# A change to a kernel

A Trainium2 kernel in Tile. Each change is traced through the code before it is run; then its result is given, and at the end why.

## The inputs

From the reference program:

~~~python
D_MODEL = 1024
BATCH = 1
SEQ = 1024
DEPTH = 1
DEC_BATCH = 8
DEC_SEQ = 8
PAST_LEN = 8192
PAGE_SIZE = 128
N_HEADS_A = 4
HEAD_K = 128
HEAD_V = 128
QK_W = N_HEADS_A * HEAD_K
WIDTH_A = N_HEADS_A * HEAD_V
QKV_W = 2 * QK_W + WIDTH_A
CONV_W = 4
CHUNK = 64
POOL_WINDOWS = (2, 4, 8, 16)
N_POOL_GROUPS = 4
POOL_GROUP = 128
WIDTH_B = N_POOL_GROUPS * POOL_GROUP
POOL_HIST = 15
D_FF = 4 * D_MODEL
EPS = 1e-6
IN_SPLITS = (QK_W, QK_W, WIDTH_A, WIDTH_A, N_HEADS_A, N_HEADS_A, WIDTH_B, D_MODEL, D_MODEL)
IN_W = 2 * QK_W + 2 * WIDTH_A + 2 * N_HEADS_A + WIDTH_B + 2 * D_MODEL
kernel_name = 'hybrid_gdn_pool_decoder_step'
_drawn_inputs = setup_inputs
def setup_inputs(seed: int = 0) -> dict:
    key = jax.random.key(seed)
    ks = jax.random.split(key, 24)
    f32 = jnp.float32
    def nrm(k, shape, scale):
        return jax.random.normal(k, shape, f32) * scale
    dt = jnp.exp(jax.random.uniform(ks[8], (DEPTH, N_HEADS_A), f32, math.log(1e-3), math.log(1e-1)))
    return {
        'x_prompt': nrm(ks[0], (BATCH, SEQ, D_MODEL), 1.0),
        'x_sample': nrm(ks[1], (DEC_BATCH, DEC_SEQ, D_MODEL), 1.0),
        'state_conv': nrm(ks[2], (DEPTH, DEC_BATCH, CONV_W - 1, QKV_W), 1.0),
        'state_pool': nrm(ks[3], (DEPTH, DEC_BATCH, POOL_HIST, WIDTH_B), 1.0),
        'state_ssm': nrm(ks[4], (DEPTH, DEC_BATCH, N_HEADS_A, HEAD_K, HEAD_V), 0.5),
        'w_in': nrm(ks[5], (DEPTH, D_MODEL, IN_W), D_MODEL ** -0.5),
        'w_conv': nrm(ks[6], (DEPTH, CONV_W, QKV_W), CONV_W ** -0.5),
        'a_log': jnp.log(jax.random.uniform(ks[7], (DEPTH, N_HEADS_A), f32, 1.0, 16.0)),
        'dt_bias': dt + jnp.log(-jnp.expm1(-dt)),
        'w_onorm': 1.0 + nrm(ks[9], (DEPTH, HEAD_V), 0.02),
        'w_pool_mix': nrm(ks[10], (DEPTH, N_POOL_GROUPS, POOL_GROUP, POOL_GROUP), POOL_GROUP ** -0.5),
        'pool_scale': 1.0 + nrm(ks[11], (DEPTH, WIDTH_B), 0.02),
        'w_a_out': nrm(ks[12], (DEPTH, WIDTH_A, D_MODEL), WIDTH_A ** -0.5),
        'w_b_out': nrm(ks[13], (DEPTH, WIDTH_B, D_MODEL), WIDTH_B ** -0.5),
        'w_o': nrm(ks[14], (DEPTH, D_MODEL, D_MODEL), D_MODEL ** -0.5),
        'g_attn': 1.0 + nrm(ks[15], (DEPTH, D_MODEL), 0.02),
        'g_mlp': 1.0 + nrm(ks[16], (DEPTH, D_MODEL), 0.02),
        'w_up': nrm(ks[17], (DEPTH, D_MODEL, D_FF), D_MODEL ** -0.5),
        'w_down': nrm(ks[18], (DEPTH, D_FF, D_MODEL), D_FF ** -0.5),
        'g_final': 1.0 + nrm(ks[19], (D_MODEL,), 0.02),
    }
def setup_inputs(seed=0):
    import zlib
    import numpy as np
    out = dict(_drawn_inputs(seed))
    spreads = {}
    factors = {'w_onorm': 8.0, 'pool_scale': 6.136, 'g_mlp': 3.396, 'g_final': 2.846}
    for name, (base, spread) in spreads.items():
        noise = np.random.default_rng([zlib.crc32(name.encode()), seed]).standard_normal(out[name].shape)
        drawn = base * np.exp(spread * noise) if base else spread * noise
        out[name] = jnp.asarray(drawn.astype(out[name].dtype))
    for name, factor in factors.items():
        out[name] = (out[name] * factor).astype(out[name].dtype)
    return out
~~~

## The kernel

This version passes the check below. Parts that the changes do not touch are left out, as marked.

~~~python
# ... lines 1 to 4 stand in the diff
import concourse.tile as tile
from concourse import mybir
F32 = mybir.dt.float32
F32R = mybir.dt.float32r
BF16 = mybir.dt.bfloat16
I32 = mybir.dt.int32
AF = mybir.ActivationFunctionType
ALU = mybir.AluOpType
PSUM = bass.MemoryType.PSUM
DRAM = bass.MemoryType.DRAM
P = 128
D = 1024
KD = D // P
NT = 1088
# ... lines 19 to 23 left out
EPS = 1e-6
WINS = (2, 4, 8, 16)
HIST = 15
CT, CB = 544, 272
G, ORDER = 8, (0, 3, 2, 1, 4, 5, 6)
# ... lines 29 to 34 left out
C_CNT = 1160
C_W = 1186
C_ID = C_W
def constants():
# ... lines 39 to 53 left out
    at = C_CNT
    for w in WINS:
        c[:, at:at + w - 1] = 1.0 / np.arange(1, w, dtype=np.float32)[None, :]
        at += w - 1
    return c
class Builder:
# ... lines 60 to 62 left out
    def name(self, s):
        self.n += 1
        return f"{s}_{self.n}"
    def tr(self, out, in_, k=P):
        self.nc.tensor.transpose(out=out, in_=in_, identity=self.ident[0:k, 0:k])
    def rsqrt(self, x, cols):
        v = self.nc.vector
        y = self.sm.tile([P, cols], F32, name=self.name("rs"), tag=f"rs{cols}", bufs=4)
        t = self.sm.tile([P, cols], F32, name=self.name("rt"), tag=f"rt{cols}", bufs=2)
        v.tensor_scalar(out=y.bitcast(I32), in0=x.bitcast(I32), scalar1=-0.5, scalar2=MAGIC,
                        op0=ALU.mult, op1=ALU.add)
        for _ in range(3):
            v.tensor_mul(t, y, y)
            v.scalar_tensor_tensor(out=t, in0=t, scalar=-0.5, in1=x, op0=ALU.mult, op1=ALU.mult)
            v.scalar_tensor_tensor(out=y, in0=t, scalar=1.5, in1=y, op0=ALU.add, op1=ALU.mult)
        return y
    def rsqrt1(self, y, s, scale, eps):
        v = self.nc.vector
        x, z, t = (self.sm.tile([P, 1], F32, name=self.name("r1"), tag=f"r1{i}", bufs=3)[0:s.shape[0], :] for i in range(3))
        v.tensor_scalar(out=x, in0=s, scalar1=scale, scalar2=eps, op0=ALU.mult, op1=ALU.add)
        v.tensor_scalar(out=y.bitcast(I32), in0=x.bitcast(I32), scalar1=-0.5, scalar2=MAGIC,
                        op0=ALU.mult, op1=ALU.add)
        v.tensor_scalar(out=z, in0=x, scalar1=-0.5, scalar2=None, op0=ALU.mult)
        for _ in range(3):
            v.scalar_tensor_tensor(out=t, in0=y, scalar=z, in1=y, op0=ALU.mult, op1=ALU.mult)
            v.scalar_tensor_tensor(out=y, in0=t, scalar=1.5, in1=y, op0=ALU.add, op1=ALU.mult)
# ... lines 89 to 97 left out
    def weights(self, src, kb, hi=None, lo=None, raw=None, pool=None, early=False):
# ... lines 99 to 101 left out
        if pool:
            hi, lo = self.big(F32R), self.big(F32R)
        elif hi is None:
            hi, lo = self.wtile("wh"), self.wtile("wl")
        hi, lo = hi[:, 0:D], lo[:, 0:D]
# ... lines 107 to 112 left out
    def wtile(self, tag):
# ... lines 114 to 116 left out
        return self.wp.tile([P, D], F32R, name=self.name(tag), tag=tag, bufs=2)
    def mm3(self, ps, wh, wl, xh, xl, first, last):
        mm = self.nc.tensor.matmul
        mm(ps, lhsT=wh, rhs=xh, start=first, stop=False)
        mm(ps, lhsT=wh, rhs=xl, start=False, stop=False)
        mm(ps, lhsT=wl, rhs=xh, start=False, stop=last)
# ... lines 123 to 130 left out
        ps = self.psmm()
# ... lines 132 to 139 left out
    def drain(self, steps):
        while True:
            try:
                next(steps)
            except StopIteration as e:
                return e.value
    def pump(self, pe, side=0):
        for q, ns in ((self.side, side), (self.bulk, pe)):
# ... lines 148 to 155 left out
    def finish_until(self, q, name):
        while any(n == name for n, _ in q):
# ... lines 158 to 162 left out
    def build(self):
        tc, nc = self.tc, self.nc
        with ExitStack() as ctx, ExitStack() as ctx2:
            self.cp = ctx.enter_context(tc.tile_pool(name="cp", bufs=1))
            self.sm = ctx.enter_context(tc.tile_pool(name="sm", bufs=1))
            self.wp = ctx.enter_context(tc.tile_pool(name="wp", bufs=1))
            self.st = ctx.enter_context(tc.tile_pool(name="st", bufs=1))
            self.dp = ctx.enter_context(tc.tile_pool(name="dp", bufs=1, space=DRAM))
            ctxp = ctx.enter_context(ExitStack())
            self.pm = ctxp.enter_context(tc.tile_pool(name="pm", bufs=1, space=PSUM))
            ctxh = ctx.enter_context(ExitStack())
            self.cq = ctxh.enter_context(tc.tile_pool(name="cq", bufs=1))
            self.hp = ctxh.enter_context(tc.tile_pool(name="hp", bufs=1))
            self.xT_d = self.dp.tile([KD, P, NT], F32, name="xT_d")
            self.x1_d = self.dp.tile([KD, P, NT], F32, name="x1_d")
            self.F_d = self.dp.tile([16, 7, P, CT], F32, name="F_d")
            self.on_d = self.dp.tile([H, P, NT], F32, name="on_d")
            self.ta_d = self.dp.tile([KD, P, NT], F32, name="ta_d")
            self.tb_d = self.dp.tile([KD, P, NT], F32, name="tb_d")
            self.tz_d = self.dp.tile([H, P, NT], F32, name="tz_d")
# ... lines 183 to 187 left out
            self.bulk, self.side, self.due = deque(), deque(), {}
            rp = ctx2.enter_context(tc.tile_pool(name="rp", bufs=1, reuse_waits="tile"))
            self.rp = rp
            with tc.tile_pool(name="p0", bufs=1, reuse_waits="tile") as self.p0:
                self.start()
            with tc.tile_pool(name="g", bufs=1, reuse_waits="tile") as self.g:
                cuts = (0,) + (2, 5, 9, 18)
                for h in range(H):
                    self.bulk.extend(("gate", self.gate(*f)) for f in fills[cuts[h]:cuts[h + 1]])
                    if h < H - 1:
                        self.bulk.append((h + 1, self.head(h + 1)))
# ... lines 199 to 203 left out
                for h in range(H):
                    self.finish_until(self.bulk, h)
                    self.finish_until(self.side, (h, 1))
                    qkv = self.qkv
                    self.pump(500, 0)
                    prep = self.prepare(h, qkv)
                    self.chain(h, *qkv[0:2], prep)
                while self.bulk or self.side:
# ... lines 212 to 241 stand in the diff
        nc, a = self.nc, self.a
        warm = self.p0.tile([P, 1], F32, name="warm")
        nc.vector.memset(warm, 0.0)
        nc.scalar.activation(out=warm, in_=warm, func=AF.Exp)
        self.xt, raws = [], []
# ... lines 247 to 250 left out
        for t in range(NCH):
            rows = P if t < 8 else 64
            x = self.p0.tile([P, D], F32, name=self.name("x"), tag="x", bufs=9)
            src = a["x_prompt"][0, t * P:(t + 1) * P, :] if t < 8 else a["x_sample"].rearrange("b t d -> (b t) d")
            nc.sync.dma_start(out=x[0:rows, :], in_=src)
            self.xt.append(x)
            for i in {2: (0, 1, 2)}.get(t, ()):
                raw = self.p0.tile([P, D], F32, name=self.name("raw"), tag="raw", bufs=3)
                nc.sync.dma_start(out=raw.rearrange("p (k c) -> p k c", k=KD),
                                  in_=self.w_in(i * 512).rearrange("(k p) c -> p k c", p=P))
                raws.append(raw)
        ps = self.psch()
        self.tr(ps[:, 0:8], vec[0:8, :], 8)
# ... lines 264 to 266 left out
        self.ss = self.sm.tile([P, NCH], F32, name="ss1")
        extra = [self.wp.tile([P, D], F32R, name=f"w{i}", tag="wr", bufs=2) for i in range(2)]
        self.first = [self.weights(None, KD, raw=raws[0], early=True), self.weights(None, KD, raw=raws[1], early=True),
                      self.weights(None, KD, raw=raws[2], hi=extra[0], lo=extra[1], early=True)]
        self.stats = [self.stats1(0)]
        self.norm1(0)
        self.bulk.append((0, self.head0(0)))
        for tb in range(1, 3):
            self.norm1(tb)
            self.finish_until(self.bulk, 0)
            self.bulk.append((0, self.head0(tb)))
        self.setup()
        self.finish_until(self.bulk, 0)
    def setup(self):
# ... lines 281 to 283 left out
        vec = self.p0.tile([P, D], F32, name="vecb", tag="x", bufs=9)[:, 0:P]
# ... lines 285 to 288 left out
        ps = self.psch()
        self.tr(ps[:, 0:61], vec[0:61, :], 61)
# ... lines 291 to 299 left out
        sc = [self.p0.tile([P, D], F32, name=f"sc{i}", tag="x", bufs=9) for i in range(2)]
# ... lines 301 to 303 left out
        sp = self.p0.tile([P, D], F32, name="sp", tag="x", bufs=9)[:, 0:512]
        nc.sync.dma_start(out=sp[0:120, :], in_=a["state_pool"].rearrange("o b t c -> (o b t) c"))
        self.scT = self.cq.tile([P, 12, 24], F32, name="scT")
        ps = self.psch()
        for m in range(12):
            self.tr(ps[:, m * 24:(m + 1) * 24], sc[m // 6][0:24, m % 6 * P:(m % 6 + 1) * P], 24)
        nc.vector.tensor_copy(self.scT.rearrange("p m t -> p (m t)"), ps[:, 0:288])
        self.spT = self.cq.tile([P, 4, 120], F32, name="spT")
        ps = self.psch()
        for m in range(4):
            self.tr(ps[:, m * 120:(m + 1) * 120], sp[0:120, m * P:(m + 1) * P], 120)
        nc.vector.tensor_copy(self.spT.rearrange("p m t -> p (m t)"), ps[:, 0:480])
        zero = self.p0.tile([P, D], F32, name="zero", tag="x", bufs=9)[:, 0:512]
# ... lines 317 to 323 left out
    def stats1(self, tb):
        nc, ss = self.nc, self.ss
        n = TBS[tb][1]
        tiles = self.tiles1(tb)
        rstd = self.sm.tile([P, 3], F32, name=self.name("rstd"), tag="rs3", bufs=4)
        for j, (t, rows) in enumerate(tiles):
            junk = self.p0.tile([P, D], BF16, name=self.name("junk"), tag="junk", bufs=1)
            nc.scalar.activation(out=junk[0:rows, :], in_=self.xt[t][0:rows, :], func=AF.Square,
                                 accum_out=ss[0:rows, t:t + 1])
            self.rsqrt1(rstd[0:rows, j:j + 1], ss[0:rows, t:t + 1], 1.0 / D, EPS)
        psr = self.psch()
        for j, (t, rows) in enumerate(tiles):
            self.tr(psr[:, j * P:j * P + rows], rstd[0:rows, j:j + 1].broadcast_to([rows, P]), rows)
        rbc = self.p0.tile([P, 384], F32, name=self.name("rbc"), tag="rbc", bufs=2)
        nc.scalar.copy(out=rbc[:, 0:n], in_=psr[:, 0:n])
        return rbc
    def norm1(self, tb):
        nc = self.nc
        t0, n = TBS[tb]
        tiles = self.tiles1(tb)
        hi = self.hp.tile([P, KD, n], F32R, name=self.name("hi"), tag=f"hi{tb}", bufs=1)
        lo = self.hp.tile([P, KD, n], F32R, name=self.name("lo"), tag=f"lo{tb}", bufs=1)
        self.act.append((hi, lo))
        rbc = self.stats[tb]
        for k in range(KD):
# ... lines 349 to 357 left out
            if k % 4 == 0:
                xs = self.p0.tile([P, 4, 384], F32, name=self.name("xs"), tag="xs", bufs=2)
# ... lines 360 to 369 left out
    def gates(self):
        nc, a, v = self.nc, self.a, self.nc.vector
        A = self.g.tile([P, 512], F32, name="ga_", tag="o", bufs=2)
        B = self.g.tile([P, 512], F32, name="gb_", tag="o", bufs=2)
# ... lines 374 to 378 left out
        nc.scalar.copy(out=w[:, :, 0:8], in_=raw)
# ... lines 380 to 388 left out
        ps = self.pstr()
        for c in range(NCH):
            rows = P if c < 8 else 64
# ... lines 392 to 429 left out
        ps = self.psch()
# ... lines 431 to 443 left out
        ps = self.psch()
# ... lines 445 to 451 left out
        ps = self.psch()
# ... lines 453 to 457 left out
    def projected(self, m, tag, w):
        R = self.rp.tile([P, 1115], F32, name=self.name("R"), tag=tag, bufs=2)
# ... lines 460 to 463 left out
    def keep(self, state, tb, ps):
        nc = self.nc
        _, R, Rs = state
# ... lines 467 to 533 left out
    def prepare(self, h, qkv):
# ... lines 535 to 538 left out
        rows = lambda t, w: t[0:P * 512].rearrange("(p c) -> p c", c=512)[:, 0:w]
# ... lines 540 to 573 left out
        for _ in zip(*grow):
            self.pump(600, 600)
        return out
    def gt(self, tag, nb, bufs=2):
# ... lines 578 to 583 left out
        ps = self.pstr()
# ... lines 585 to 589 left out
    def products(self, h, qT, kT, c0, nb):
# ... lines 591 to 597 left out
        sq = self.sm.tile([P, 2, nb], F32, name=self.name("sqk"), tag=f"sqk{nb}", bufs=2)
# ... lines 599 to 606 left out
        def squares(src, which):
# ... lines 608 to 610 left out
            for i in range(nb):
                junk = g.tile([P, P], BF16, name=self.name("jk"), tag="jk", bufs=1)
# ... lines 613 to 615 left out
        ps = squares(kT, 1)
# ... lines 617 to 640 left out
    def grow(self, N, T, U):
# ... lines 642 to 648 left out
        Z = self.gt("Z", nb)
        ps = self.pstr()
# ... lines 651 to 655 left out
        ps = self.pstr()
# ... lines 657 to 661 left out
        Z = self.gt("Z", nb)
        ps = self.pstr()
# ... lines 664 to 670 left out
        ps = self.pstr()
# ... lines 672 to 682 left out
        Z = self.gt("Z", nb)
        ps = self.pstr()
# ... lines 685 to 687 left out
        nc.scalar.copy(out=Z[64:P, 0:256], in_=ps[64:P, 0:256])
        yield
        ps = self.pstr()
# ... lines 691 to 695 left out
    def chain(self, h, qT, kT, prep):
# ... lines 697 to 701 left out
        S = None
        for r in prep[0:2]:
            c0, nb, kd, vs, qk, U, br2, rq = (r[k] for k in ("c0", "nb", "kd", "vs", "qk", "U", "br2", "rq"))
            o = g.tile([P, 512], F32, name=self.name("o"), tag="o", bufs=2)
            for i in range(nb):
# ... lines 707 to 734 left out
                S = Sn
# ... lines 736 to 746 left out
    def small(self, tag, bufs=2):
# ... lines 748 to 760 left out
        ps = self.pstr()
# ... lines 762 to 802 left out
    def normed(self, h, c0, nb, o, rq):
        nc, v, g = self.nc, self.nc.vector, self.g
        so = self.sm.tile([P, nb], F32, name=self.name("so"), tag=f"so{nb}", bufs=2)
        for i in range(nb):
            junk = g.tile([P, P], BF16, name=self.name("jo"), tag="jo", bufs=1)
# ... lines 808 to 817 left out
        ps = self.pstr()
# ... lines 819 to 848 left out
    def pool_branch(self):
# ... lines 850 to 861 left out
        for gi, win in reversed(list(enumerate(WINS))):
            cnt = C_CNT + sum(WINS[:gi]) - gi
            w = self.weights(self.w_in(2056 + gi * P), KD)
            A, B = self.big(), self.big()
# ... lines 866 to 869 left out
            for tb, (t0, n) in enumerate(TBS):
                ps = self.gemm(w, 0, self.hT, tb)
                np_ = min(n, NP - t0)
                nc.scalar.copy(out=A[:, HIST + t0:HIST + t0 + np_], in_=ps[:, 0:np_])
                if np_ < n:
                    nc.scalar.copy(out=As[:, :, HIST:23], in_=ps[:, np_:n].rearrange("p (b t) -> p b t", t=8))
                tick()
            nc.gpsimd.tensor_copy(pt[:, gi, 0:15], A[:, NP:NP + 15])
            nc.gpsimd.tensor_copy(pt[:, gi, 15:79].rearrange("p (b t) -> p b t", t=8), As[:, :, HIST:23])
            L = HIST + NP
            src, srcs, step = A, As, 1
            other, others = B, Bs
            Cc = self.big() if win > 2 else None
            Cs = self.mx.tile([P, 8, 23], F32, name=self.name("Cs"), tag="As", bufs=4) if win > 2 else None
            while step < win:
                lo = 2 * step - 1
                v.tensor_tensor(out=other[:, lo:L], in0=src[:, lo:L], in1=src[:, lo - step:L - step], op=ALU.add)
                v.tensor_tensor(out=others[:, :, lo:23], in0=srcs[:, :, lo:23], in1=srcs[:, :, lo - step:23 - step],
                                op=ALU.add)
                if src is A:
                    src, srcs, other, others = other, others, Cc, Cs
                else:
                    src, srcs, other, others = other, others, src, srcs
                step *= 2
            pl = self.big()
            v.scalar_tensor_tensor(out=pl[:, win - 1:NP], in0=src[:, HIST + win - 1:L], scalar=1.0 / win,
                                   in1=A[:, HIST + win - 1:L], op0=ALU.mult, op1=ALU.subtract)
            v.tensor_tensor(out=pl[:, 0:win - 1], in0=src[:, HIST:HIST + win - 1], in1=C[:, cnt:cnt + win - 1],
                            op=ALU.mult)
            v.tensor_tensor(out=pl[:, 0:win - 1], in0=pl[:, 0:win - 1], in1=A[:, HIST:HIST + win - 1],
                            op=ALU.subtract)
            v.scalar_tensor_tensor(out=pl[:, NP:NT].rearrange("p (b t) -> p b t", t=8), in0=srcs[:, :, HIST:23],
                                   scalar=1.0 / win, in1=As[:, :, HIST:23], op0=ALU.mult, op1=ALU.subtract)
            pend.append((ticks + 3, self.pool_mix(gi, wm, pl)))
# ... lines 904 to 906 left out
        for f in self.rest:
            for i, _ in enumerate(f):
# ... lines 909 to 912 left out
        t = self.big()
        ps = self.psch()
        for gi in range(4):
            self.tr(ps[0:79, gi * P:(gi + 1) * P], pt[:, gi, :])
# ... lines 917 to 920 left out
    def pool_mix(self, gi, wm, pl):
        nc, v = self.nc, self.nc.vector
        hi, lo = self.big(F32R), self.big(F32R)
        for tb, (t0, n) in enumerate(TBS):
            ps = self.psch()
            nc.tensor.matmul(ps[:, 0:n], lhsT=wm[:, gi * P:(gi + 1) * P], rhs=pl[:, t0:t0 + n], start=True, stop=True)
            nc.scalar.activation(out=hi[:, t0:t0 + n], in_=ps[:, 0:n], func=AF.Copy, scale=self.p_scale(gi))
            v.scalar_tensor_tensor(out=lo[:, t0:t0 + n], in0=ps[:, 0:n], scalar=self.p_scale(gi),
                                   in1=hi[:, t0:t0 + n].bitcast(F32), op0=ALU.mult, op1=ALU.subtract)
            if tb < 2:
                yield True
        self.ob[gi] = hi, lo
    def sub(self, tiles):
        return lambda k, tb: tuple(t[:, TBS[tb][0]:TBS[tb][0] + TBS[tb][1]] for t in tiles[k])
    def split(self, hi, lo, f, eng=None):
        self.nc.scalar.copy(out=hi, in_=f)
        (eng or self.nc.vector).tensor_tensor(out=lo, in0=f, in1=hi.bitcast(F32), op=ALU.subtract)
    def gate_z(self, h):
# ... lines 939 to 941 left out
        hi, lo = self.big(F32R), self.big(F32R)
        for tb, (t0, n) in enumerate(TBS):
            on, t = self.tmp(), self.tmp()
            nc.gpsimd.dma_start(out=on[:, 0:n], in_=self.on_d[h, :, t0:t0 + n])
            nc.gpsimd.dma_start(out=t[:, 0:n], in_=self.tz_d[h, :, t0:t0 + n])
            v.tensor_tensor(out=on[:, 0:n], in0=on[:, 0:n], in1=t[:, 0:n], op=ALU.mult)
            self.split(hi[:, t0:t0 + n], lo[:, t0:t0 + n], on[:, 0:n])
# ... lines 949 to 956 stand in the diff
                u = []
                for i, (x, d) in enumerate(((self.oa, self.ta_d), (self.ob, self.tb_d))):
                    wk = [t[:, 4 * i:4 * i + 4, :] for t in w]
                    t = self.tmp()
                    nc.sync.dma_start(out=t[:, 0:n], in_=d[m, :, t0:t0 + n])
                    ps = self.gemm(wk, 0, self.sub(x), tb, 4)
                    v.scalar_tensor_tensor(out=t[:, 0:n], in0=t[:, 0:n], scalar=1.0, in1=ps, op0=ALU.add, op1=ALU.mult)
                    u.append(t)
                v.tensor_tensor(out=u[0][:, 0:n], in0=u[0][:, 0:n], in1=u[1][:, 0:n], op=ALU.add)
                for c in range(2):
                    lo, hi = max(t0, c * CT), min(t0 + n, (c + 1) * CT)
                    if lo < hi:
# ... lines 969 to 974 stand in the diff
        self.npp = getattr(self, "npp", -1) + 1
        return self.pp(("b1", "b2", "b1", "b3")[self.npp % 4])
    def halves(self, t):
# ... lines 978 to 985 stand in the diff
        cols = slice(c * CT, (c + 1) * CT)
        for i in range(KD):
            kt, j = i // 2, i % 2
            m = kt + 4 * j
            w = self.weights(self.a["w_o"][0, :, m * P:(m + 1) * P], KD)
            x = self.tmp()
            nc.sync.dma_start(out=x, in_=self.xT_d[m, :, cols])
            ps = self.ppn()
            for b in range(2):
                for k in range(KD):
                    xh, xl = (t[:, k % 2, b * CB:(b + 1) * CB] for t in self.mg[c][k // 2])
                    self.mm3(ps[:, b, 0:CB], w[0][:, k, :], w[1][:, k, :], xh, xl, k == 0, k == KD - 1)
            if c == 1 and i in (1, 4):
                self.norm2(0, self.acc0, i == 4)
            v.scalar_tensor_tensor(out=self.halves(x), in0=ps[:, :, 0:CB], scalar=0.5, in1=self.halves(x),
                                   op0=ALU.mult, op1=ALU.add)
            nc.gpsimd.dma_start(out=self.x1_d[m, :, cols], in_=x)
            if j == 0:
                F = self.fp.tile([P, 7, CB], F32, name=self.name("F"), tag="F", bufs=1)
            nc.scalar.activation(out=F[:, 2 * j:2 * j + 2, :], in_=self.halves(x), func=AF.Copy, scale=self.g_mlp(m))
            if i == 0:
                nc.scalar.activation(out=acc, in_=x, func=AF.Square)
            else:
                t = self.tmp()
                nc.scalar.activation(out=t, in_=x, func=AF.Square)
                nc.gpsimd.tensor_tensor(out=acc, in0=acc, in1=t, op=ALU.add)
# ... lines 1012 to 1017 stand in the diff
                sub(4, 1, 0)
                sub(5, 3, 4)
                sub(1, 3, 1)
                sub(6, 2, 5)
                for q, s in enumerate((0, 2, 5, 4, 1, 3, 6)):
                    self.split(ops[q][0][:, kt, :], ops[q][1][:, kt, :], F[:, s, :])
        if c == 0:
            self.acc0 = acc
        else:
            self.acc1 = acc
    def norm2(self, c, acc, second):
        nc, v = self.nc, self.nc.vector
        cuts = [(b, j, min(P, CB - j * P)) for b in range(2) for j in range(3)]
# ... lines 1031 to 1037 stand in the diff
            for n, (b, j, rows) in enumerate(cuts):
                v.tensor_scalar(out=ss[0:rows, n:n + 1], in0=ps[0:rows, n:n + 1], scalar1=1.0 / D, scalar2=EPS,
# ... lines 1040 to 1046 stand in the diff
    def a_raw(self, i):
        if not hasattr(self, "raws"):
            self.raws, self.aops, self.ss_ = {}, {}, {}
        if i < 16 and i not in self.raws:
            tag = ("wr", "wl")[i % 2]
            self.raws[i] = [self.wp.tile([P, 4, 256], F32, name=self.name("raw"), tag=tag, bufs=2) for _ in range(2)]
            for j, t in enumerate(self.raws[i]):
                self.nc.sync.dma_start(out=t, in_=self.a["w_up"][0, j * 512:(j + 1) * 512, i * 256:(i + 1) * 256]
                                       .rearrange("(k p) c -> p k c", p=P))
    def a_op(self, i, q):
        if i >= 16:
            return
        nc, v = self.nc, self.nc.vector
        half = lambda t, n: t[:, :, n * P:(n + 1) * P]
        r0, r1 = self.raws[i]
        a11, a21, a12, a22 = half(r0, 0), half(r0, 1), half(r1, 0), half(r1, 1)
        if q == 2:
            self.ss_[i] = self.fp.tile([P, 3, 512], F32, name=self.name("S"), tag="F", bufs=1)
        S = [self.ss_[i][:, n, :].rearrange("p (k c) -> p k c", k=4) for n in range(3)] if q >= 2 else None
        if q == 2:
            v.tensor_tensor(out=S[0], in0=a21, in1=a22, op=ALU.add)
            v.tensor_tensor(out=S[1], in0=S[0], in1=a11, op=ALU.subtract)
        elif q == 4:
            v.tensor_tensor(out=S[2], in0=a11, in1=a21, op=ALU.subtract)
# ... lines 1071 to 1077 stand in the diff
    def product(self, i, q, ps, c, first):
        ah, al = self.aops[i, q]
        bh, bl = self.B[c][q]
        mm, out = self.nc.tensor.matmul, ps[:, c, 0:CB]
        for k in range(4):
# ... lines 1083 to 1085 left out
    def up_pair(self, i, cs, side):
        nc, v = self.nc, self.nc.vector
        sl = slice(cs[0], cs[-1] + 1)
        at = lambda t: self.halves(t)[:, sl, :]
        b1, b2, b3 = (self.pp(t) for t in ("b1", "b2", "b3"))
        c1, c16, c5, c167, h21 = (None,) * 5
        def run(q, ps, first):
            for c in cs:
                self.product(i, q, ps, c, first)
        def copied(ps, t=None):
            t = self.tmp() if t is None else t
            nc.scalar.copy(out=at(t), in_=ps[:, sl, 0:CB])
            return t
        def done(src, t, row, n):
            rb = self.rb.rearrange("p (c n t) -> p n c t", c=2, n=2)[:, n, sl, :]
            v.scalar_tensor_tensor(out=at(t), in0=src, scalar=0.0, in1=rb, op0=ALU.max, op1=ALU.mult)
            nc.scalar.activation(out=at(t), in_=at(t), func=AF.Square)
            if (row, n) != (0, 1):
                keep(t, (0, 1, 5)[row + n])
        def keep(t, q):
            nc.sync.dma_start(out=self.F_d[i, q].rearrange("p (c t) -> p c t", c=2)[:, sl, :], in_=at(t))
        def less(o, a, b, q):
            nc.gpsimd.tensor_tensor(out=at(o), in0=at(a), in1=at(b), op=ALU.subtract)
            keep(o, q)
# ... lines 1110 to 1164 stand in the diff
        for g in range(G):
            order = [(0, 0), (0, 1), (1, 1), (1, 0)]
            for n, (c, pp) in enumerate(order if g % 2 == 0 else [(1 - c, pp) for c, pp in order]):
                if g and n == 0:
# ... lines 1169 to 1199 stand in the diff
            _, _, f, args = self.ev.pop(0)
# ... lines 1201 to 1209 stand in the diff
        for j in range(2):
            src = self.a["w_down"][0, g * 512:(g + 1) * 512, pp * 512:(pp + 1) * 512]
            self.nc.sync.dma_start(out=r[j].rearrange("p (k c) -> p k c", k=2),
                                   in_=src.rearrange("(k j p) c -> j p k c", j=2, p=P)[j])
        self.raws[g, pp, "d"] = [[t.rearrange("p (n i c) -> p i n c", i=2, c=P)[:, i] for t in r] for i in range(2)]
    def da_sum(self, g, pp, q):
        po = self.nc.gpsimd
        (a11, a12), (a21, a22) = self.raws[g, pp, "d"]
        if (g, pp) not in self.ss_:
            if (g, pp) == (0, 0):
                t = self.fp.tile([P, 3, 512], F32, name=self.name("S"), tag="F", bufs=1)
                S = [t[:, n, :] for n in (0, 1, 2, 1)]
            else:
                t, u = (self.wp.tile([P, D], F32, name=self.name("S"), tag="wh", bufs=2) for _ in range(2))
                S = [z[:, n * 512:(n + 1) * 512] for z in (t, u) for n in range(2)]
            self.ss_[g, pp] = [s.rearrange("p (n c) -> p n c", c=P) for s in S]
        S = self.ss_[g, pp]
        if q == 3:
            po.tensor_tensor(out=S[0], in0=a21, in1=a22, op=ALU.add)
        elif q == 2:
            po.tensor_tensor(out=S[1], in0=S[0], in1=a11, op=ALU.subtract)
        elif q == 4:
            po.tensor_tensor(out=S[2], in0=a11, in1=a21, op=ALU.subtract)
        elif q == 5:
            po.tensor_tensor(out=S[3], in0=a12, in1=S[1], op=ALU.subtract)
# ... lines 1235 to 1253 stand in the diff
        xv = lambda i, n: self.xs[pp, i, c][:, :, n * CB:(n + 1) * CB]
        def run(q, ps, first):
            for j, g in enumerate(gs):
                ah, al = self.aops[g, pp, q]
                bh, bl = (t.rearrange("p (k t) -> p k t", k=2) for t in self.bops[g, c, q])
                for p in range(2):
                    for k in range(2):
                        for n, (l, r) in enumerate(((ah, bh), (ah, bl), (al, bh))):
                            nc.tensor.matmul(ps[:, p, 0:CB], lhsT=l[:, k, p, :], rhs=r[:, k, :],
                                             start=first and j + k + n == 0,
                                             stop=j == len(gs) - 1 and k == 1 and n == 2, skip_group_check=not first)
        def copied(ps):
            t = self.halves(self.tmp())
            nc.scalar.copy(out=t, in_=ps[:, :, 0:CB])
# ... lines 1268 to 1297 stand in the diff
            def side():
                self.t += len(gs)
                self.events(self.t)
                if todo:
# ... lines 1302 to 1341 stand in the diff
            nc.sync.dma_start(out=self.o["y_prompt"][0, t0:t0 + n, :], in_=y[0:n, :])
        if n < rows:
            nc.sync.dma_start(out=self.o["y_sample"].rearrange("b t d -> (b t) d")[t0 + n - NP:t0 + rows - NP, :],
                              in_=y[n:rows, :])
_INS = ["x_prompt", "x_sample", "state_conv", "state_pool", "state_ssm", "w_in", "w_conv", "a_log", "dt_bias",
# ... lines 1347 to 1351 left out
def kernel(**inputs):
    import concourse.bacc as bacc
    from concourse.bass_utils import run_bass_kernel_spmd
# ... lines 1355 to 1363 left out
    return tuple(r.results[0][f"out_{n}_dram"] for n, _ in _OUTS)
~~~

## The check

Each version is built for the chip and then run in the instruction-level simulator with its race detector on. The run must end, and the outputs must be finite and agree with the reference within bounds. A version can fail by a data race, a semaphore race, a deadlock, NaN or inf, wrong values, a read of memory that it has not written, or a refusal by the build. The simulator fills memory that was never written with NaN and refuses most reads of bytes that still belong to an earlier tile. Tile gives a tile its slot at its first write; tiles of one tag take their slots in the order in which the code first writes them, while other ready work may be reordered; a deadlock over slots is found when the kernel is built.

## Change 1, to the kernel above

~~~diff
--- before.py
+++ after.py
@@ -1,4 +1,5 @@
 from collections import deque
+from heapq import heappop, heappush
 from contextlib import ExitStack
 import numpy as np
 import concourse.bass as bass
@@ -212,30 +213,31 @@
                     self.pump(1e4, 1e4)
                 self.rest = [self.gate(*f) for f in fills[cuts[H]:]]
             ctx2.close()
-            right = lambda nm: ctx.enter_context(tc.tile_pool(name=nm, bufs=1, side="right", reuse_waits="tile"))
-            self.X = right("X")
+            right = lambda nm, to: to.enter_context(tc.tile_pool(name=nm, bufs=1, side="right", reuse_waits="tile"))
+            ctxx = ExitStack()
+            self.X = right("X", ctxx)
             with tc.tile_pool(name="mx", bufs=1, side="right", reuse_waits="tile") as self.mx:
                 self.pool_branch()
                 ctxh.close()
-                self.Ya = ctx.enter_context(tc.tile_pool(name="Ya", bufs=1, reuse_waits="tile"))
-                self.Yb = ctx.enter_context(tc.tile_pool(name="Yb", bufs=1, reuse_waits="tile"))
+                self.Y = ctx.enter_context(tc.tile_pool(name="Y", bufs=1, reuse_waits="tile"))
                 self.outs()
             del self.mx
             ctxp.close()
+            ctxx.close()
+            self.X = right("Z", ctx)
+            self.places = ([(-300, ("Y", n)) for n in (16, 17)] + [(-290, ("X", n)) for n in range(18)]
+                           + [(-270 + n // 8, ("Y", n)) for n in range(16)])
             with tc.tile_pool(name="pu", bufs=1, space=PSUM, reuse_waits="tile") as self.pu:
-                self.fp = right("fp")
+                self.fp = right("fp", ctx)
                 self.rb = self.fp.tile([P, NT], F32, name="rb")
                 self.B = []
                 self.project(0)
                 self.project(1)
-                self.up_all()
-                self.down_all()
+                with tc.manual_schedule():
+                    self.up_all()
+                    self.down_all()
     def big(self, dt=F32):
         return self.X.tile([P, NT], dt, name=self.name("big"), tag="big", bufs=18)
-    def bigy(self, dt=F32, b=False):
-        if b:
-            return self.Yb.tile([P, NT], dt, name=self.name("bigyb"), tag="bigyb", bufs=8)
-        return self.Ya.tile([P, NT], dt, name=self.name("bigy"), tag="bigy", bufs=10)
     def tmp(self):
         return self.st.tile([P, 544], F32, name=self.name("tmp"), tag="tmp", bufs=5)
     def start(self):
@@ -949,8 +951,8 @@
         self.oa.append((hi, lo))
     def outs(self):
         nc, v = self.nc, self.nc.vector
-        self.mg = [[tuple(self.bigy(F32R, not c).rearrange("p (m t) -> p m t", m=2) for _ in range(2)) for _ in range(4)]
-                   for c in range(2)]
+        y = [self.place(("Y", n), F32R).rearrange("p (m t) -> p m t", m=2) for n in range(16)]
+        self.mg = [[(y[8 * c + 2 * k], y[8 * c + 2 * k + 1]) for k in range(4)] for c in range(2)]
         for m in range(KD):
             w = self.weights([self.a[k][0, :, m * P:(m + 1) * P] for k in ("w_a_out", "w_b_out")], KD)
             for tb, (t0, n) in enumerate(TBS):
@@ -969,6 +971,13 @@
                         g = self.mg[c][m // 2]
                         at = slice(lo - c * CT, hi - c * CT)
                         self.split(g[0][:, m % 2, at], g[1][:, m % 2, at], u[0][:, lo - t0:hi - t0])
+    def place(self, at, dt):
+        pool, n = at
+        return {"X": self.X, "Y": self.Y}[pool].tile([P, NT], dt, name=self.name("z"), tag=f"z{n}", bufs=1)
+    def slot(self, until, dt=F32R):
+        at = heappop(self.places)[1]
+        heappush(self.places, (until, at))
+        return self.place(at, dt)
     def pp(self, tag="b1"):
         return self.pu.tile([P, 2, 512], F32, name=self.name("pp"), tag=tag, bufs={"b1": 2}.get(tag, 1))
     def ppn(self):
@@ -978,8 +987,7 @@
         return t.rearrange("p (b t) -> p b t", b=2)
     def project(self, c):
         nc, v = self.nc, self.nc.vector
-        home = lambda q: self.big(F32R) if c == 0 or q < 2 else self.bigy(F32R, q < 6)
-        ops = [tuple(home(q).rearrange("p (k t) -> p k t", k=4) for _ in range(2)) for q in range(7)]
+        ops = [tuple(self.slot(2 * q - 12).rearrange("p (k t) -> p k t", k=4) for _ in range(2)) for q in range(7)]
         self.B.append(ops)
         home = (self.fp, "tq") if c == 0 else (self.st, "acc")
         acc = home[0].tile([P, CT], F32, name=self.name("acc"), tag=home[1], bufs=1)
@@ -1012,6 +1020,7 @@
             if j == 1:
                 if i == KD - 1 and c == 1:
                     self.a_raw(0)
+                    self.a_raw(1)
                     self.a_op(0, 0)
                     self.a_op(0, 1)
                 sub = lambda o, a, b: v.tensor_tensor(out=F[:, o, :], in0=F[:, a, :], in1=F[:, b, :], op=ALU.subtract)
@@ -1031,7 +1040,7 @@
         if not second:
             ss = self.sm.tile([P, 6], F32, name=self.name("ss2"), tag="ms6", bufs=2)
             v.memset(ss, 1.0)
-            ps = self.ppn()[:, 0, :]
+            ps = self.pp()[:, 0, :]
             for n, (b, j, rows) in enumerate(cuts):
                 nc.tensor.matmul(ps[0:rows, n:n + 1], lhsT=acc[:, b * CB + j * P:b * CB + j * P + rows],
                                  rhs=self.one, start=True, stop=True)
@@ -1040,7 +1049,7 @@
                                 op0=ALU.mult, op1=ALU.add)
             self.rstd2 = self.rsqrt(ss, 6)
             return
-        ps = self.ppn()
+        ps = self.pp()
         for n, (b, j, rows) in enumerate(cuts):
             self.tr(ps[:, b, j * P:j * P + rows], self.rstd2[0:rows, n:n + 1].broadcast_to([rows, P]), rows)
         nc.scalar.copy(out=self.halves(self.rb[:, c * CT:(c + 1) * CT]), in_=ps[:, :, 0:CB])
@@ -1071,7 +1080,7 @@
         elif q == 5:
             v.tensor_tensor(out=S[1], in0=a12, in1=S[1], op=ALU.subtract)
         src = (a11, a12, S and S[1], S and S[0], S and S[2], S and S[1], a22)[q]
-        t = self.bigy(F32R)
+        t = self.slot(q - 216 if i == 0 else 14 * (i - 16) + 2 * q + 2)
         hi, lo = (t[:, n * 512:(n + 1) * 512].rearrange("p (k c) -> p k c", k=4) for n in range(2))
         self.split(hi, lo, src)
         self.aops[i, q] = hi, lo
@@ -1110,55 +1119,61 @@
         def plus(ps, t):
             v.tensor_tensor(out=at(t), in0=at(t), in1=ps, op=ALU.add)
         run(0, b1, True)
+        side(0)
         c1 = copied(b1, self.fp.tile([P, CT], F32, name=self.name("tq"), tag="tq", bufs=1))
-        side(0)
         run(1, b2, True)
+        side(1)
         plus(b2[:, sl, 0:CB], c1)
         done(at(c1), c1, 0, 0)
-        side(1)
         run(2, b1, False)
+        side(2)
         c16 = copied(b1)
-        side(2)
         run(3, b3, True)
+        side(3)
         c5 = copied(b3)
-        side(3)
         run(4, b1, False)
+        side(4)
         c167 = copied(b1)
         plus(at(c167), c5)
         done(at(c5), c5, 1, 1)
-        side(4)
         run(5, b3, False)
+        side(5)
         plus(b3[:, sl, 0:CB], c16)
         done(at(c16), c16, 0, 1)
         t2, t4 = (self.wp.tile([P, D], F32, name=self.name("t24"), tag="wh", bufs=2)[:, 0:CT] for _ in range(2))
         less(c167, c16, c1, 3)
         less(c16, c5, c16, 4)
         less(t2, c5, c167, 2)
-        side(5)
         run(6, b1, False)
+        side(6)
         h21 = self.tmp()
         done(b1[:, sl, 0:CB], h21, 1, 0)
         less(t4, h21, t2, 6)
-        side(6)
     def up_all(self):
         def first(q):
+            self.t += 1
             if q + 2 < 7:
                 self.a_op(0, q + 2)
-            if q == 0:
-                self.a_raw(1)
             if q in (1, 4):
                 self.norm2(1, self.acc1, q == 4)
+        def second(q):
+            self.t += 1
+            if q == 0:
+                self.a_raw(2)
+            self.a_op(1, q)
+        self.t = -224
         self.up_pair(0, (0,), first)
-        self.up_pair(0, (1,), lambda q: self.a_op(1, q))
+        self.up_pair(0, (1,), second)
         for i in range(1, 16):
             def side(q):
+                self.t += 2
                 if q == 0:
-                    self.a_raw(i + 1)
+                    self.a_raw(i + 2)
                 self.a_op(i + 1, q)
                 if i == 14 and q == 3:
                     self.plan_down()
                 elif i == 15:
-                    self.events(2 * q - 12)
+                    self.events(self.t)
             self.up_pair(i, (0, 1), side)
     def plan_down(self):
         self.steps, self.t = [], 0
@@ -1169,31 +1184,34 @@
                     self.steps[-1][0].append(g)
                 else:
                     self.steps.append(([g], c, pp))
-        use, t = {}, 0
+        use, self.until, t = {}, {}, 0
         for gs, c, pp in self.steps:
             for n, q in enumerate(ORDER):
                 for j, g in enumerate(gs):
-                    use.setdefault(("A", g, pp, q), t + n * len(gs) + j)
-                    use.setdefault(("B", g, c, q), t + n * len(gs) + j)
+                    for k in (("A", g, pp, q), ("B", g, c, q)):
+                        use.setdefault(k, t + n * len(gs) + j)
+                        self.until[k] = t + n * len(gs) + j + 1
             t += 7 * len(gs)
         self.end, self.bops, self.ev = t, {}, []
         at = lambda t, f, *args: self.ev.append((t, len(self.ev), f, args))
         for (kind, g, n, q), u in use.items():
             if kind == "B":
                 at(u - 13, self.db_load, g, n, q)
-                at(u - 5, self.db_op, g, n, q)
+                at(u - 6, self.db_op, g, n, q)
+                at(u - 5, self.low, "B", g, n, q)
             else:
                 u = 2 * u - 8 if (g, n) == (0, 0) else u
                 if q == 0:
-                    at(u - 16, self.da_raw, g, n)
+                    at(u - 20, self.da_raw, g, n)
                 if 2 <= q < 6:
-                    at(max(u - 9, -12), self.da_sum, g, n, q)
-                at(u - 5, self.da_op, g, n, q)
+                    at(max(u - 10, -12), self.da_sum, g, n, q)
+                at(u - 6, self.da_op, g, n, q)
+                at(u - 5, self.low, "A", g, n, q)
         for n, (pp, c) in enumerate(((0, 0), (1, 0), (1, 1), (0, 1))):
             at(7 * n - 8, self.x_load, pp, c)
         at(self.end - 40, self.g_load)
         self.ev.sort(key=lambda e: e[:2])
-        self.xs, self.ys = {}, {}
+        self.xs, self.ys, self.lows = {}, {}, {}
         self.events(-15)
     def events(self, t):
         while self.ev and self.ev[0][0] <= t:
@@ -1201,9 +1219,9 @@
             f(*args)
     def x_load(self, pp, c):
         for i in range(2):
-            x = self.xs[pp, i, c] = self.bigy(b=True).rearrange("q (p t) -> q p t", p=2)
+            x = self.xs[pp, i, c] = self.slot(1e6, F32).rearrange("q (p t) -> q p t", p=2)
             for p in range(2):
-                self.nc.scalar.dma_start(out=x[:, p, :], in_=self.x1_d[4 * pp + 2 * p + i, :, c * CT:(c + 1) * CT])
+                self.nc.sync.dma_start(out=x[:, p, :], in_=self.x1_d[4 * pp + 2 * p + i, :, c * CT:(c + 1) * CT])
     def da_raw(self, g, pp):
         tag = ("wr", "wl")[pp]
         r = [self.wp.tile([P, D], F32, name=self.name("raw"), tag=tag, bufs=2) for _ in range(2)]
@@ -1235,19 +1253,25 @@
     def da_op(self, g, pp, q):
         (a11, a12), (a21, a22) = self.raws[g, pp, "d"]
         S = self.ss_.get((g, pp), (None,) * 4)
-        t = self.big(F32R) if pp else self.bigy(F32R)
+        t = self.slot(self.until["A", g, pp, q])
         hi, lo = (t[:, n * 512:(n + 1) * 512].rearrange("p (n c) -> p n c", c=P) for n in range(2))
-        self.split(hi, lo, (a11, a12, S[1], S[0], S[2], S[3], a22)[q])
+        f = (a11, a12, S[1], S[0], S[2], S[3], a22)[q]
+        self.nc.scalar.copy(out=hi, in_=f)
+        self.lows["A", g, pp, q] = hi, lo, f
         self.aops[g, pp, q] = [t.rearrange("p (k b) c -> p k b c", k=2) for t in (hi, lo)]
     def db_load(self, g, c, q):
-        t = self.big(F32R)
+        t = self.slot(self.until["B", g, c, q])
         hi, lo = (t[:, n * CT:(n + 1) * CT] for n in range(2))
         self.nc.sync.dma_start(out=lo.bitcast(F32).rearrange("p (k t) -> p k t", k=2),
                                in_=self.F_d[2 * g:2 * g + 2, q, :, c * CB:(c + 1) * CB].rearrange("k p t -> p k t"))
         self.bops[g, c, q] = hi, lo
     def db_op(self, g, c, q):
         hi, lo = self.bops[g, c, q]
-        self.split(hi, lo, lo.bitcast(F32))
+        self.nc.scalar.copy(out=hi, in_=lo.bitcast(F32))
+        self.lows["B", g, c, q] = hi, lo, lo.bitcast(F32)
+    def low(self, *k):
+        hi, lo, f = self.lows.pop(k)
+        self.nc.vector.tensor_tensor(out=lo, in0=f, in1=hi.bitcast(F32), op=ALU.subtract)
     def down_step(self, gs, c, pp, side):
         nc, v, po = self.nc, self.nc.vector, self.nc.gpsimd
         b1, b2, b3 = (self.pp(t) for t in ("b1", "b2", "b3"))
@@ -1268,30 +1292,15 @@
             return t
         def add(x, t, eng):
             eng.tensor_tensor(out=x, in0=x, in1=t, op=ALU.add)
-        run(0, b1, True)
-        c1 = copied(b1)
-        add(xv(0, 0), c1, po)
-        side()
-        run(3, b3, True)
-        add(xv(1, 1), b3[:, :, 0:CB], v)
-        side()
-        run(2, b1, False)
-        c16 = copied(b1)
-        add(xv(0, 1), c16, po)
-        side()
-        run(1, b2, True)
-        add(xv(0, 0), b2[:, :, 0:CB], v)
-        side()
-        run(4, b1, False)
-        c167 = copied(b1)
-        add(xv(1, 1), c167, po)
-        side()
-        run(5, b3, False)
-        add(xv(0, 1), b3[:, :, 0:CB], v)
-        side()
-        run(6, b1, False)
-        add(xv(1, 0), b1[:, :, 0:CB], v)
-        side()
+        for q in ORDER:
+            b = {0: b1, 3: b3, 2: b1, 1: b2, 4: b1, 5: b3, 6: b1}[q]
+            run(q, b, q in (0, 1, 3))
+            side()
+            if q in (0, 2, 4):
+                x = xv(*{0: (0, 0), 2: (0, 1), 4: (1, 1)}[q])
+                add(x, copied(b), po)
+            else:
+                add(xv(*{3: (1, 1), 1: (0, 0), 5: (0, 1), 6: (1, 0)}[q]), b[:, :, 0:CB], v)
     def down_all(self):
         todo = []
         for n, (gs, c, pp) in enumerate(self.steps):
@@ -1302,40 +1311,61 @@
                     todo.pop(0)()
             self.down_step(gs, c, pp, side)
             if n == len(self.steps) - 3:
-                todo.extend(lambda j=j, c=c, s=s: self.last_half(c, j, s) for j in range(5) for s in range(2))
+                self.outputs(c)
+                todo.extend(lambda j=j, c=c: self.last_tile(c, j, (0, 1)) for j in range(5))
+                todo.append(lambda c=c: self.last_rstd(c))
             elif n == len(self.steps) - 2:
-                todo.extend(lambda j=j, c=c: self.last_half(c, j, 1) for j in range(5))
+                self.outputs(c)
+                todo.extend(lambda j=j, c=c: (self.last_tile(c, j, (1,)), self.last_out(1 - c, j)) for j in range(5))
         for f in todo:
             f()
         for j in range(5):
-            self.last_half(c, j, 0)
+            self.last_tile(c, j, (0,))
+        self.last_rstd(c)
+        for j in range(5):
+            self.last_out(c, j)
     def g_load(self):
-        self.gf = self.big()[:, 0:D]
+        self.gf = self.slot(1e6, F32)[:, 0:D]
         self.nc.gpsimd.dma_start(out=self.gf, in_=self.a["g_final"].unsqueeze(0).broadcast_to([P, D]))
-    def last_half(self, c, j, s):
+    def outputs(self, c):
+        sq = self.sm.tile([P, 2, 6], F32, name=self.name("sqf"), tag="sqf", bufs=2)
+        self.nc.vector.memset(sq, 0.5)
+        self.ys[c] = sq, [self.slot(1e6, F32)[:, 0:D] for _ in range(5)], {}
+    def last_tile(self, c, j, halves):
         nc, v = self.nc, self.nc.vector
+        sq, y, held = self.ys[c]
         rows = min(P, CT - j * P)
-        if (c, j) not in self.ys:
-            sq = self.sm.tile([P, 2], F32, name=self.name("sqf"), tag="sqf", bufs=6)
-            self.ys[c, j] = self.big()[0:rows, 0:D], sq[0:rows, :]
-        y, sq = self.ys[c, j]
-        half = slice(s * 512, (s + 1) * 512)
-        ps = self.ppn()[0:rows, 0, :] if c == 0 and s == 0 else self.pp()[0:rows, 0, :]
-        for m in range(4):
-            self.tr(ps[:, m * P:(m + 1) * P], self.xs[s, m % 2, c][:, m // 2, j * P:j * P + rows])
-        junk = self.tmp()[0:rows, 0:512]
-        nc.scalar.activation(out=junk, in_=ps, func=AF.Square, accum_out=sq[:, s:s + 1])
-        done = (c, j, "half") in self.ys
-        self.ys[c, j, "half"] = True
-        if not done:
-            v.tensor_tensor(out=y[:, half], in0=ps, in1=self.gf[0:rows, half], op=ALU.mult)
-            return
-        ms, rstd = (self.sm.tile([P, 1], F32, name=self.name(t), tag=t, bufs=2)[0:rows, :] for t in ("msf", "rsf"))
-        v.tensor_tensor(out=ms, in0=sq[:, 0:1], in1=sq[:, 1:2], op=ALU.add)
-        self.rsqrt1(rstd, ms, 1.0 / D, EPS)
-        other = slice((1 - s) * 512, (2 - s) * 512)
-        nc.scalar.activation(out=y[:, other], in_=y[:, other], func=AF.Copy, scale=rstd)
-        v.scalar_tensor_tensor(out=y[:, half], in0=ps, scalar=rstd, in1=self.gf[0:rows, half], op0=ALU.mult, op1=ALU.mult)
+        if len(halves) == 2 or j % 2 == 0:
+            self.pair = self.pp() if halves != (0,) or j != 2 else self.pp("b2")
+        for s in halves:
+            ps = self.pair[0:rows, s if len(halves) == 2 else j % 2, :]
+            for m in range(4):
+                self.tr(ps[:, m * P:(m + 1) * P], self.xs[s, m % 2, c][:, m // 2, j * P:j * P + rows])
+        for s in halves:
+            ps = self.pair[0:rows, s if len(halves) == 2 else j % 2, :]
+            junk = self.tmp()[0:rows, 0:512]
+            nc.scalar.activation(out=junk, in_=ps, func=AF.Square, accum_out=sq[0:rows, s, j:j + 1])
+            half = slice(s * 512, (s + 1) * 512)
+            if halves == (0,):
+                held[j] = ps
+            else:
+                v.tensor_tensor(out=y[j][0:rows, half], in0=ps, in1=self.gf[0:rows, half], op=ALU.mult)
+    def last_rstd(self, c):
+        v, sq = self.nc.vector, self.ys[c][0]
+        x = self.sm.tile([P, 6], F32, name=self.name("msf"), tag="ms6", bufs=2)
+        v.tensor_tensor(out=x, in0=sq[:, 0, :], in1=sq[:, 1, :], op=ALU.add)
+        v.tensor_scalar(out=x, in0=x, scalar1=1.0 / D, scalar2=EPS, op0=ALU.mult, op1=ALU.add)
+        self.ys[c, "rstd"] = self.rsqrt(x, 6)
+    def last_out(self, c, j):
+        nc, v = self.nc, self.nc.vector
+        _, ys, held = self.ys[c]
+        rows = min(P, CT - j * P)
+        y, rstd = ys[j][0:rows, :], self.ys[c, "rstd"][0:rows, j:j + 1]
+        todo = slice(512, D) if held else slice(0, D)
+        nc.scalar.activation(out=y[:, todo], in_=y[:, todo], func=AF.Copy, scale=rstd)
+        if held:
+            v.scalar_tensor_tensor(out=y[:, 0:512], in0=held[j], scalar=rstd, in1=self.gf[0:rows, 0:512],
+                                   op0=ALU.mult, op1=ALU.mult)
         t0 = c * CT + j * P
         n = max(0, min(rows, NP - t0))
         if n:
~~~

### Trace

1. Hunks in order.
 - Import of `heappop`, `heappush`.
 - Pools: `X` goes on its own stack `ctxx`, closed after `ctxp`. `Ya` (10 slots) and `Yb` (8) become `Y`. A new right pool `Z` takes the name `self.X`. `self.places` lists 36 places. `up_all` and `down_all` run under `tc.manual_schedule()`.
 - `bigy` is removed; `outs` uses `place(("Y", n))`, n = 0..15.
 - `place` and `slot`: one tag `z{n}`, bufs=1, per pool, chosen by a heap keyed on `until`.
 - `project`: 14 slots, until `2 * q - 12`; `a_raw(1)` is added at the end of c = 1.
 - `norm2`: `ppn` becomes `pp`, tag `b1`.
 - `a_op`: slot until `q - 216`, or `14 * (i - 16) + 2 * q + 2`.
 - `up_pair`: each `side(q)` moves to just after `run(q)`.
 - `up_all`: a counter `self.t` starts at -224; `a_raw` moves one pair earlier; the events call becomes `self.events(self.t)`.
 - `plan_down`: `self.until`; event times moved; `low` events.
 - `x_load`, `da_op`, `db_load`, `db_op`, `low`: slots, and the split in two halves.
 - `down_step` becomes a loop; the final output is rewritten (`outputs`, `last_tile`, `last_rstd`, `last_out`).

2. Pools. Do Z and Y fit where X, Ya and Yb stood? Tags z0..z17 in each are 18 slots of 1088·4 = 4352 bytes, equal to `big` bufs=18 and to 10+8. `mx` closes before `ctxx.close()`, so the right side unwinds in order, and `fp` opens after Z. The space is unchanged.

3. Heap in `project`. project(0) pops Y16, Y17 (-300), then X0..X11. project(1) pops X12..X17, then Y0..Y7 (-270). `Y0..Y7` hold `self.mg[0]`, last read by project(0), so those reads precede the new writes in code order. At i = 7 of project(1), `a_op(0, 0)` and `a_op(0, 1)` pop Y8 and Y9, part of `self.mg[1]`; its last matmuls, those of i = 7, stand above that line. Closed.

4. `a_raw` moved earlier. `a_raw(1)` takes two `wl` tiles; the last `w[1]` readers are the i = 7 matmuls above it. `a_raw(2)` (tag `wr`) runs in `second(0)`, after `a_op(0, 6)` at `first(4)`. For general i, `a_raw(i + 2)` replaces raws[i], whose readers `a_op(i, q)` ran during pair i-1. At i = 14 and 15 the guard `i < 16` does nothing. Closed.

5. Steady places. After project(1), Y8..Y15 (8 places) serve the A operands. `a_op(0, 0..6)` take Y8..Y14; `a_op(1, 0)` takes Y15; `a_op(1, 1)` pops -216, the place of A(0,0), last read by `run(0)` of the second pair, already emitted. `a_op(1, 2)` pops A(0,1), read by `run(1)`, also emitted. A middle trip, `a_op(8, q)`, takes the place freed one product earlier in the same way. The 28 B places carry -12..0, four per q, and are not reached before pair 15.

6. `slot` compares nothing with the current time: `at = heappop(self.places)[1]` gives the smallest `until`, passed or not. The safety of a place therefore rests on when the events are issued. Is `self.t` right then?
 - `self.t = -224`; `first` adds 7 (-217); `second` adds 7 (-210).
 - Pairs i = 1..13 add 14 each: -210 + 182 = -28.
 - Pair 14: q = 0 gives -26, q = 3 gives -20. There `self.plan_down()` is called, and its first line is still `self.steps, self.t = [], 0`.
 - So q = 4, 5, 6 give 2, 4, 6, and pair 15 at q = 0 gives 8. The removed line gave `2 * q - 12`, which is -12.

7. Could another line restore the counter? The printed `plan_down` uses a local `t` afterwards and ends with `self.events(-15)`, which does not assign it; `up_all` only adds. No line restores it, so the first call in pair 15 is `events(8)`.

8. What does `events(-15)` issue? A(0,0) has u = 2·pos - 8, so `da_raw` falls at -28; `da_op` starts at -14 and `db_load` at -13. Only the raw load of tag `wr` runs, over raws[14], whose reads ended in pair 13. No slot is taken yet.

9. Places when `events(8)` runs, just after `run(0)` of pair 15. One spare has until -14 (A(14,6)). Value -12 has five: `B[0][0]` and `B[1][0]` (four tiles) and A(15,0). Values -10, -8, ..., 0 have five each. Those whose last reader is already emitted number 1 + 5 = 6.

10. How many slots does `events(8)` request? `x_load` at -8, -1, 6: six. `db_load` with u - 13 ≤ 8: g = 0, c = 0 at u 0..6 and c = 1 at u 14..20: fourteen. `da_op` with u - 6 ≤ 8: A(0,0) and A(0,1), fourteen. The total is 34, against six that are free. In time order the first seven are `da_op` (-14), `db_load` (-13), then one of each at -12, `db_load` (-11), and both at -10. The seventh pops a place with until -10, read by `run(1)` of pair 15, which is emitted after this `side(0)`.

11. Is that merely a late wait? Later slots pop -8, whose tiles are read by `run(2)`. `run(2, b1, False)` accumulates into b1, and `c1 = copied(b1, ...)` must read b1 first. That copy is a `nc.scalar.copy`, now emitted after `side(0)`. The `da_op` and `db_op` copies in `events(8)` are also on ScalarE and precede it. The Trainium skill's PSUM page says the ScalarE queue is strict FIFO. So a ScalarE write waits for the release of a tile read by `run(2)`, `run(2)` waits for `c1`, and `c1` stands behind that write. This is a cycle. Under the manual schedule, which by its name keeps code order, the seventh slot already cannot be granted.

12. Remaining places briefly. `low` reads hi, lo and f one tick after the copies. `sq` is set to 0.5 before partial rows. In `down_step` the first matmuls on b1, b2, b3 have `first` true for q in (0, 1, 3). `last_tile` reuses `self.pair` with bank s or j % 2. No failure there is met earlier.

13. The wrong counter is certain, at a fixed point of the program, and independent of timing. Issuing the down events 20 ticks early puts first writes of 28 of the 34 tiles ahead of the last reads of their places. The expected result is a slot deadlock found at build.

Verdict before the run: it deadlocks (chance of passing: 4 in 100).

### Result

The version deadlocked.

~~~text
DeadlockException: Deadlock detected!
Tile z_1914_12815 (needed by I-12816, InstTensorCopy from kernel.py::1259) is waiting for a slot of tag 'z16' of pool 'Z' (bufs=1); all of that tag's slots are held by z_1501_8505.
Tile z_1912_12808 (needed by I-12809, InstDMACopy from kernel.py::1224) is waiting for a slot of tag 'z2' of pool 'Z' (bufs=1); all of that tag's slots are held by z_1435_7912.
If the tiles on a line above must be live at the same time, raise bufs= for their tag or give some of them another tag.
  line 1391, in kernel: with tile.TileContext(nc) as tc:
~~~

## Trying a fix

Step 6 found the reset. Lines 1224 and 1259 are `x_load` and `da_op`, the twelfth and fourteenth slots, places X2 and X16 of until -8, as step 11 describes. Restored times expose another slip: `da_sum(0, 1, 3)` at -2 takes a `wh` slot before `t4`; both orders need mending.

~~~diff
--- before.py
+++ after.py
@@ -1177,5 +1177,5 @@
             self.up_pair(i, (0, 1), side)
     def plan_down(self):
-        self.steps, self.t = [], 0
+        self.steps = []
         for g in range(G):
             order = [(0, 0), (0, 1), (1, 1), (1, 0)]
@@ -1205,5 +1205,5 @@
                     at(u - 20, self.da_raw, g, n)
                 if 2 <= q < 6:
-                    at(max(u - 10, -12), self.da_sum, g, n, q)
+                    at(max(u - 10, -12 if (g, n) == (0, 0) else 1), self.da_sum, g, n, q)
                 at(u - 6, self.da_op, g, n, q)
                 at(u - 5, self.low, "A", g, n, q)
~~~

Pair 15 now runs from -12 to 0, and `down_all` starts at 0. Slots requested at -12 are 4 of 6 free, and 18 of 36 at 0. Sums for (0, 1) start at 1, before their copy at 2 and after `t2` and `t4`. The remaining risk is `g_load`: at 203 the live tiles count 37 against 36 places, so one load waits for the next product, apparently without a cycle. Chance of passing: 77 in 100.

The patched version passed the check.

The run confirms that both lines together pass the check; the patched version was not run on a chip. The patch cures the fault and keeps the change. `self.steps = []` keeps the count; saving and restoring `self.t` around `self.plan_down()` would do the same. The second hunk gives up early starts of two sums, -2 and -1 becoming 1; no run tested it alone, so "both orders need mending" is unproven for it.

## Why change 1 failed

The rule: a slot is granted only after its holder's last use, so that use must not depend on the waiter, whether through data or, where `tc.manual_schedule()` keeps code order, by standing behind it in an engine's queue. It comes from the message and the code, where `tc.manual_schedule()` keeps each engine in code order. Before the change pair 15 passed `2 * q - 12`, which no reset in `plan_down` could reach.

The same rule covers `wh`, by the code alone. Its two slots would hold the tile of S[0] and S[1] and `t2` when `less(t4, h21, t2, 6)` asks for one. That instruction itself reads `t2`, and the q = 5 sum that still reads S[1] stands behind it on the same engine. Before the change `u - 9` put the first of these sums at -1, in `side(6)`, and `side(6)` stood after `less(t4, ...)`.

On a chip. The build stops while the instructions are being ordered, so no program exists and nothing reaches a chip.

The trace in hindsight. The verdict before the run was right. Step 6 decided it by following `self.t` through `plan_down`; steps 9 to 11 gave the heap keys and the cycle through `c1`.

Step 11 is false in "the seventh slot already cannot be granted". The seventh to eleventh pop until -10, read by `run(1)`, which does not need `c1`. The message blocks two later requests, both on places of until -8. Step 12 is also inexact: for an A operand `low` reads hi and f and writes lo; only for a B operand, whose f is lo, does it read lo. The other numbers recount: 34 requests, six free, 28 early.

The result settles that the wait cannot resolve itself, the doubt raised in step 11. The first build stopped before the closings in steps 3 to 5 and 12 could be run; the patched version passed with those lines in place. The trace did not compare the times of `da_sum` with `t2` and `t4`. That order shows only once the counter is kept.

To carry over. When a change makes a running counter drive slot-taking events, follow every assignment to that counter, resets in a function called midway included. Then compare the slots requested at each call with those whose last use is already written, for every tag that the events write. Where the last use comes later in the code, the request may simply wait, as the seventh to eleventh here could; it deadlocks when that use depends on the waiter or, under the manual schedule, stands behind it in a queue.
